# Two-layer transformer trunk with gated linear attention and differential attention

A Trainium2 kernel in Tile, and a series of changes to it. Each change is traced through the code, then its result is given.

The kernel runs a gated linear attention layer, a convolutional feed-forward block, a differential attention layer and a second feed-forward block over 1024 tokens. Float32 operands are split into an F32R high part and a remainder, and most products are summed in PSUM from three matmuls. Weights stream through the `raw` tag (four slots) into split tiles in the `u` tag (44 slots), paced by `take` and `prefetch`. Rotated keys and queries are stored to the DRAM tiles `kd` and `qd` and loaded again per head, while the main loop interleaves scores, weights, value products and the `fill` work by step. The PE, ACT and sync queues keep the order of the code, and tracked dependencies between tile accesses supply the waits.

## The inputs

The reference program's inputs, by name, type and shape:

~~~text
x: float32 [1, 1024, 1024]
attn_norm_w: float32 [2, 1024]
ffn_norm_w: float32 [2, 1024]
gla_w_qkvg: float32 [1, 1024, 3072]
gla_w_gk1: float32 [1, 1024, 16]
gla_w_gk2: float32 [1, 16, 512]
gla_b_gk: float32 [1, 512]
gla_onorm_w: float32 [1, 256]
gla_w_o: float32 [1, 1024, 1024]
kv_norm_w: float32 [1024]
w_kv: float32 [1024, 2048]
diff_w_q: float32 [1, 1024, 1024]
diff_lambda: float32 [1, 4, 64]
diff_subln_w: float32 [1, 128]
diff_w_o: float32 [1, 1024, 1024]
ffn_w_in: float32 [2, 1024, 5632]
ffn_conv_w: float32 [2, 3, 5632]
ffn_conv_b: float32 [2, 5632]
ffn_w_out: float32 [2, 2816, 1024]
final_norm_w: float32 [1024]
~~~

## The kernel

This version passes the check below. Parts that the changes do not touch are left out, as marked.

~~~python
import math
from collections import deque
from contextlib import ExitStack
import concourse.bass as bass
import concourse.tile as tile
from concourse import mybir
from concourse._compat import with_exitstack
F32 = mybir.dt.float32
F32R = mybir.dt.float32r
BF16 = mybir.dt.bfloat16
AF = mybir.ActivationFunctionType
ALU = mybir.AluOpType
AX = mybir.AxisListType
P = 128
S = 1024
D = 1024
ND = D // P
NB = S // P
HALF = 512
EPS = 1e-6
GH, GK, GV, GR = 4, 128, 256, 16
AH, HD, VD = 8, 64, 128
DFF = 2816
NF = DFF // P
NSLOT = 44
T256 = 7
WIN = 4
LASTF = 4
VGP = 4
OGP = 4
LAM_INIT = 0.8 - 0.6 * math.exp(-0.3 * 1)
NEG = -3.0e38
G_ATTN0, G_FFN0, G_FFN1, G_KV, G_ATTN1, G_FINAL = range(6)
@with_exitstack
def trunk(
    ctx: ExitStack,
    tc: tile.TileContext,
    xT: bass.AP,
    gains: bass.AP,
    gk1: bass.AP,
    gk2: bass.AP,
    bgk: bass.AP,
    onorm: bass.AP,
    w_gla: bass.AP,
    w_go: bass.AP,
    w_in: bass.AP,
    conv: bass.AP,
    w_out: bass.AP,
    w_v: bass.AP,
    w_k: bass.AP,
    w_q: bass.AP,
    lam_p: bass.AP,
    subln: bass.AP,
    w_do: bass.AP,
    cos_t: bass.AP,
    sin_t: bass.AP,
    ident_t: bass.AP,
    maskb_t: bass.AP,
    out: bass.AP,
):
    nc = tc.nc
    PE, ACT, DVE, POOL = nc.tensor, nc.scalar, nc.vector, nc.gpsimd
    const = ctx.enter_context(tc.tile_pool(name="const", bufs=1))
    up = ctx.enter_context(tc.tile_pool(name="up", bufs=NSLOT))
    sm = ctx.enter_context(tc.tile_pool(name="sm", bufs=3))
    pp = ctx.enter_context(tc.tile_pool(name="pp", bufs=8, space=bass.MemoryType.PSUM))
    dram = ctx.enter_context(tc.tile_pool(name="dram", bufs=1, space=bass.MemoryType.DRAM))
    count = [0]
    def uid(s):
        count[0] += 1
        return f"{s}_{count[0]}"
    def U(name, dt=F32):
        return up.tile([P, 1026], dt, tag="u", name=uid(name))[:, 0:1024]
    def rawtile(name):
        return up.tile([P, 1024], F32, tag="raw", name=uid(name), bufs=4)
    def PS(name):
        return pp.tile([P, 512], F32, tag="p", name=uid(name))
    def H(hf):
        return slice(hf * HALF, (hf + 1) * HALF)
    def tt(eng, o, a, b, op):
        eng.tensor_tensor(out=o, in0=a, in1=b, op=op)
    def stt(eng, o, a, s, b, op0, op1):
        eng.scalar_tensor_tensor(out=o, in0=a, scalar=s, in1=b, op0=op0, op1=op1)
    def lo_of(eng, lo, x, hi, scale=1.0):
        stt(eng, lo, x, scale, hi.bitcast(F32), ALU.mult, ALU.subtract)
    ctx.enter_context(tc.manual_schedule(engines={PE.engine, ACT.engine, nc.sync.engine}))
    ACT.preload_act_table_set("natural_log_exp_and_others")
    gains_sb = const.tile([P, 6, ND], F32, name="gains_sb")
    nc.sync.dma_start(gains_sb, gains.rearrange("p (g d) -> p g d", g=6))
    ones = const.tile([P, P], F32, name="ones")
    POOL.memset(ones, 1.0)
    nhalf = const.tile([P, NB], F32, name="nhalf")
    POOL.memset(nhalf, -0.5)
    def gain(g, d):
        return gains_sb[:, g, d:d + 1]
# ... lines 96 to 103 left out
    def plan_ffn(l):
        for i in range(NF):
            plan.append((w_in[l, i], w_in[l, NF + i], "pair"))
        for hf in range(2):
            for f in range(NF):
                plan.append((w_out[l, f], None))
    plan_ffn(0)
    def plan_v(c):
        for j in range(4):
            plan.append((w_v[c * 4 + j], (G_KV, 2 * j, 2)))
    plan_v(0)
    plan_v(1)
    for hh in range(AH):
        plan.append((w_k[hh], (G_KV, 0, 8)))
        plan.append((w_q[hh], (G_ATTN1, 0, 8)))
    for j in range(ND):
        plan.append((w_do[j], None))
    plan_ffn(1)
    loaded, ready = deque(), deque()
    nxt, pair, first = [0], [], [True]
    LOADS, AHEAD, WENG = 3, 2, DVE
    def emit_load():
        src, *g = plan[nxt[0]]
        nxt[0] += 1
        raw = rawtile("raw")
        nc.sync.dma_start(raw, src)
        if g[-1] == "pair":
            raw = raw, rawtile("raw")
            nc.sync.dma_start(raw[1], g[0])
        loaded.append((raw, g[-1]))
    def emit_split(eng=None):
        eng = eng or WENG
        if pair:
            emit_piece()
            return
        if not loaded:
            emit_load()
        raw, g = loaded.popleft()
        if g == "pair":
            pair.append(pieces(*raw, first[0]))
            first[0] = False
            emit_piece()
            return
        hi = U("wh", F32R)
        lo = U("wl", F32R)
        if g is not None:
            gi, k0, nk = g
            rv = raw.rearrange("p (k n) -> p k n", k=nk)
            gb = gains_sb[:, gi, k0:k0 + nk].unsqueeze(2).broadcast_to([P, nk, 1024 // nk])
            tt(eng, rv, rv, gb, ALU.mult)
        ACT.activation(hi, raw, AF.Copy)
        if eng is POOL:
            tt(POOL, lo, raw, hi.bitcast(F32), ALU.subtract)
        else:
            lo_of(DVE, lo, raw, hi)
        ready.append((hi, lo))
    def halves(x, name, eng=None):
        t = U(name, F32R)
        ACT.activation(t[:, H(0)], x, AF.Copy)
        if eng is POOL:
            tt(POOL, t[:, H(1)], x, t[:, H(0)].bitcast(F32), ALU.subtract)
        else:
            lo_of(DVE, t[:, H(1)], x, t[:, H(0)])
        return t
    def pieces(ra, rg, first):
# ... lines 169 to 171 left out
        tt(POOL, s1, a21, a22, ALU.add)
        tt(POOL, s2, s1, a11, ALU.subtract)
        tt(POOL, a21, a11, a21, ALU.subtract)
        yield halves(a11, "wp")
        if first:
            yield halves(a12, "wp")
        yield halves(s2, "wp")
        tt(POOL, s2, a12, s2, ALU.subtract)
        if not first:
            yield halves(a12, "wp")
# ... lines 182 to 186 left out
    def emit_piece():
        ready.append(next(pair[0]))
    def prefetch(n, eng=None):
        while len(ready) < n and (pair or loaded or nxt[0] < len(plan)):
            emit_split(eng)
        while nxt[0] < len(plan) and (not loaded if plan[nxt[0]][-1] == "pair" else
                                      len(loaded) + len(ready) < max(n, LOADS)):
            emit_load()
    def take():
        prefetch(1)
        r = ready.popleft()
        prefetch(AHEAD)
        return r
    def proj_half(w, X, hf, ps=None, ks=range(ND)):
        wh, wl = (t.rearrange("p (k n) -> p k n", k=ND) for t in w)
        o = PS("pf") if ps is None else ps
        for k in ks:
            xh, xl = X[k]
            PE.matmul(o, wh[:, k], xh[:, H(hf)], start=(k == 0), stop=False)
            PE.matmul(o, wl[:, k], xh[:, H(hf)], start=False, stop=False)
            PE.matmul(o, wh[:, k], xl[:, H(hf)], start=False, stop=(k == ND - 1))
        return o
    def proj_F(w, X):
        return [proj_half(w, X, hf) for hf in range(2)]
    def rsqrt_small(y, ssq_ps, n, width, eps=None):
        m = sm.tile([P, NB], F32, tag="rs_m", name=uid("rs_m"))[:, 0:width]
        t = sm.tile([P, NB], F32, tag="rs_t", name=uid("rs_t"))[:, 0:width]
        y0 = sm.tile([P, NB], F32, tag="rs_y", name=uid("rs_y"))[:, 0:width]
        if eps is None:
            DVE.tensor_scalar(out=m, in0=ssq_ps, scalar1=1.0 / n, scalar2=EPS, op0=ALU.mult, op1=ALU.add)
        else:
            stt(DVE, m, ssq_ps, 1.0 / n, eps, ALU.mult, ALU.add)
        tt(POOL, y0, m, nhalf[:, 0:width], ALU.pow)
# ... lines 220 to 223 left out
    def bcast_rows(col8, hf):
        ps = PS("rb")
        for b in range(4):
            c = col8[:, 4 * hf + b:4 * hf + b + 1]
            PE.matmul(ps[:, b * P:(b + 1) * P], c.broadcast_to([P, P]), ident, start=True, stop=True)
        return ps
    def split(x, scale=1.0, eng=DVE):
        xh = U("xh", F32R)
        xl = U("xl", F32R)
        ACT.activation(xh, x, AF.Copy, scale=scale)
        if eng is POOL:
            tt(POOL, xl, x, xh.bitcast(F32), ALU.subtract)
        else:
            lo_of(DVE, xl, x, xh, scale)
        return xh, xl
    class Norm:
        pool_adds = ND - 1
        def __init__(self, g=None, want_split=True):
            self.X, self.n, self.g, self.want = [], 0, g, want_split
        def add(self, x):
            d = self.n
            self.n += 1
            if self.want:
                self.X.append(split(x, scale=1.0 if self.g is None else gain(self.g, d)))
            if d == 0:
                self.acc = U("ssq")
                ACT.activation(self.acc, x, AF.Square)
            else:
                sq = U("sq")
                ACT.activation(sq, x, AF.Square)
                tt(POOL if d < self.pool_adds else DVE, self.acc, self.acc, sq, ALU.add)
        def finish1(self):
            st = PS("st")
            for b in range(NB):
                PE.matmul(st[:, b:b + 1], self.acc[:, b * P:(b + 1) * P], ones[:, 0:1], start=True, stop=True)
            self.rtok = sm.tile([P, NB], F32, tag="rtok", name=uid("rtok"), bufs=2)
            rsqrt_small(self.rtok, st[:, 0:NB], D, NB)
        def finish2(self):
            self.rbc = U("rbc")
            for hf in range(2):
                DVE.tensor_copy(self.rbc[:, H(hf)], bcast_rows(self.rtok, hf))
    class Wide(Norm):
        pool_adds = ND // 2
        def __init__(self, g, hs):
            super().__init__(g, False)
            self.hs, self.xs, self.f = hs, [], {q: [] for q in ("11", "21", "22", "t1", "t2", "t3", "t4")}
        def add(self, x):
# ... lines 271 to 277 left out
            if d < ND // 2:
                f["11"].append(halves(a, "xp"))
                tt(DVE, a, b, a, ALU.subtract)
                f["t1"].append(halves(a, "xp"))
                self.xs.append(xs)
                return
            t1, b12 = (self.xs[0][:, H(hf)] for hf in range(2))
            tt(POOL, b12, b, b12, ALU.subtract)
            f["21"].append(halves(a, "xp"))
            tt(DVE, t1, b, t1, ALU.subtract)
            f["t2"].append(halves(t1, "xp"))
            tt(DVE, a, a, t1, ALU.subtract)
            f["t3"].append(halves(b12, "xp", POOL))
            f["t4"].append(halves(a, "xp"))
            f["22"].append(halves(b, "xp", POOL))
            self.xs.pop(0)
    class Late:
        def __init__(self, g=None):
            self.g, self.X = g, []
            self.acc = U("ssq")
            self.rtok = sm.tile([P, NB], F32, tag="rtok", name=uid("rtok"), bufs=2)
            self.rbc = U("rbc")
        def add(self, d, hf, x):
            a, x = self.acc[:, H(hf)], x[:, H(hf)]
            if d == 0:
                ACT.activation(a, x, AF.Square)
            else:
                sq = U("sq")[:, H(0)]
                ACT.activation(sq, x, AF.Square)
                tt(DVE, a, a, sq, ALU.add)
            if hf == 0:
                self.X.append((U("xh", F32R), U("xl", F32R)) if self.g is None else U("hg"))
            t = self.X[d]
            if self.g is None:
                ACT.activation(t[0][:, H(hf)], x, AF.Copy)
                lo_of(DVE, t[1][:, H(hf)], x, t[0][:, H(hf)])
            else:
                ACT.activation(t[:, H(hf)], x, AF.Copy, scale=gain(self.g, d))
        def finish1(self, hf):
            st = PS("st")
            for b in range(4):
                c = hf * HALF + b * P
                PE.matmul(st[:, b:b + 1], self.acc[:, c:c + P], ones[:, 0:1], start=True, stop=True)
            rsqrt_small(self.rtok[:, 4 * hf:4 * hf + 4], st[:, 0:4], D, 4)
        def finish2(self, hf):
            DVE.tensor_copy(self.rbc[:, H(hf)], bcast_rows(self.rtok, hf))
            if self.g is None:
                return
            for d in range(ND):
                o = self.X[d][:, H(hf)]
                tt(POOL if d % 3 == 2 else DVE, o, o, self.rbc[:, H(hf)], ALU.mult)
                nc.sync.dma_start(out[d][:, H(hf)], o)
    hs = [[dram.tile([P, S], F32, name=f"hs{l}_{d}") for d in range(ND)] for l in range(2)]
    md = [[dram.tile([P, 2, S], F32, name=f"md{l}_{j}") for j in range(NF // 2)] for l in range(2)]
# ... lines 332 to 338 left out
    X = nm.X
    tps = proj_F(take(), X)
    ident = const.tile([P, P], F32, name="ident")
# ... lines 342 to 345 left out
    ACT.activation(g2h, g2raw, AF.Copy)
    lo_of(DVE, g2h[64:96], g2raw[64:96], g2h[64:96])
    bgk_sb = const.tile([P, GH], F32, name="bgk_sb")
    nc.sync.dma_start(bgk_sb, bgk)
# ... lines 350 to 353 left out
    def blocks(t):
        return t.rearrange("p (b t) -> p b t", t=P)
    class Decay:
        def __init__(self, hd):
            self.hd = hd
        def gate(self):
            bias = bgk_sb[:, self.hd:self.hd + 1]
            ab = U("ab")
            self.mn = U("mn")
            for hf in range(2):
                gp = PS("gp")
                PE.matmul(gp, g2h[:, self.hd * P:(self.hd + 1) * P], T[:, H(hf)], start=True, stop=True)
                ACT.activation(ab[:, H(hf)], gp, AF.Abs, bias=bias)
                DVE.tensor_scalar(out=self.mn[:, H(hf)], in0=gp, scalar1=bias, scalar2=0.0, op0=ALU.add, op1=ALU.min)
            ACT.activation(ab, ab, AF.Exp, scale=-1.0)
            ACT.activation(ab, ab, AF.Ln, bias=1.0)
            tt(POOL, self.mn, self.mn, ab, ALU.subtract)
        def scan(self):
            b = self.b = U("b")
            for n in range(NB):
                tk = slice(n * P, (n + 1) * P)
                DVE.tensor_tensor_scan(out=b[:, tk], data0=ones, data1=self.mn[:, tk], initial=0.0,
                                       op0=ALU.mult, op1=ALU.add)
            self.dm = U("dm")
            tt(POOL, blocks(self.dm), blocks(b), blocks(b)[:, :, 63:64].broadcast_to([P, NB, P]), ALU.subtract)
        def exps(self):
            self.ep = U("ep")
            ACT.activation(self.ep, self.dm, AF.Exp, scale=inv)
            ACT.activation(self.dm, self.dm, AF.Exp, scale=-inv)
            ACT.activation(self.b, self.b, AF.Exp, scale=inv)
            self.dec = sm.tile([P, NB], F32, tag="dec", name=uid("dec"), bufs=2)
            DVE.tensor_copy(self.dec, blocks(self.b)[:, :, P - 1])
    class Head:
        def __init__(self, hd):
            self.hd = hd
            self.V = [U("v"), U("v")]
            self.W = [U("wg"), U("wg")]
            self.og, self.a, self.ssq = {}, {}, {}
            self.st = None
        def q(self, hf):
            if hf == 0:
                self.w = take()
                self.qps = []
            self.qps.append(proj_half(self.w, X, hf))
        def q_out(self):
            self.qr = U("qr")
            for hf in range(2):
                tt(DVE, self.qr[:, H(hf)], self.qps[hf], nm.rbc[:, H(hf)], ALU.mult)
        def k(self, hf):
            if hf == 0:
                self.w = take()
                self.kps = []
            else:
                prefetch(VGP)
            self.kps.append(proj_half(self.w, X, hf))
        def k_out(self):
            self.km = U("kr")
            for hf in range(2):
                tt(DVE, self.km[:, H(hf)], self.kps[hf], nm.rbc[:, H(hf)], ALU.mult)
            del self.kps, self.qps, self.w
        def decayed(self, dk):
            self.dec = dk.dec
            tt(DVE, self.km, self.km, dk.dm, ALU.mult)
            self.qm = U("qm")
            stt(DVE, self.qm, self.qr, qscale, dk.ep, ALU.mult, ALU.mult)
            self.ke = U("ke")
            tt(POOL, blocks(self.ke), blocks(self.km), blocks(dk.ep)[:, :, P - 1:P].broadcast_to([P, NB, P]), ALU.mult)
            stt(DVE, self.qr, self.qr, qscale, dk.b, ALU.mult, ALU.mult)
            self.qi = self.qr
        def vg(self, n):
# ... lines 424 to 441 left out
            sg = sm.tile([P, GV], F32, tag="t256", name=uid("sg"), bufs=T256)
# ... lines 443 to 447 left out
        def scores(self, n):
# ... lines 449 to 453 left out
            sc = sm.tile([P, P], F32, tag="t128", name=uid("sc"), bufs=5)
            ACT.activation(sc, wk[:, 0:P], AF.Copy)
            POOL.affine_select(out=sc, in_=sc, pattern=[[1, P]], compare_op=ALU.is_ge, fill=0.0, base=0,
                               channel_multiplier=-1)
            ket = None
            if n < NB - 1:
                ket = sm.tile([P, P], F32, tag="t128", name=uid("ket"), bufs=5)
                DVE.tensor_copy(ket, wk[:, P:2 * P])
            self.a[n] = sc, ket, wk
        def outputs(self, n):
# ... lines 464 to 475 left out
            if n < NB - 1:
                s = sm.tile([P, GV], F32, tag="t256", name=uid("state"), bufs=T256)
                if n == 0:
                    DVE.tensor_copy(s, wk[:, 2 * P:4 * P])
                else:
                    stt(DVE, s, self.st, self.dec[:, n:n + 1], wk[:, 2 * P:4 * P], ALU.mult, ALU.add)
                self.st = s
            if i == 0:
                self.ssq[j] = sm.tile([P, NB], F32, tag="ossq", name=uid("ossq"), bufs=2)
            junk = sm.tile([P, GV], F32, tag="t256", name=uid("junk"), bufs=T256)
# ... lines 486 to 488 left out
        def norm(self, j):
            ro = sm.tile([P, NB], F32, tag="ro", name=uid("ro"), bufs=2)
            rsqrt_small(ro[:, 0:4], self.ssq[j][:, 0:4], GV, 4)
            for i in range(4):
                w = self.W[j][:, i * GV:(i + 1) * GV]
                ACT.activation(w, w, AF.Copy, scale=ro[:, i:i + 1])
        def turn(self, j):
            og = self.og[j] = U("og")
            for e in range(2):
                tp = PS("tp")
                for i in range(4):
                    PE.transpose(tp[:, i * P:(i + 1) * P], self.W[j][:, i * GV + e * P:i * GV + (e + 1) * P], ident)
                DVE.tensor_copy(og[:, H(e)], tp)
    od = [dram.tile([P, 2, S], F32, name=f"od{i}") for i in range(GH - 1)]
    def spill(hd, head, j):
        if hd < GH - 1:
            nc.sync.dma_start(od[hd][:, :, H(j)], head.og.pop(j).rearrange("p (e t) -> p e t", e=2))
    decs = [Decay(hd) for hd in range(GH)]
    hds = [None] * GH
    def begin(hd):
        hds[hd] = Head(hd)
    side = {}
    def after(hd, u, f, *a):
        side.setdefault(12 * hd + u, []).append((f, a))
    def gate_rank():
        tf = U("tf")
        for hf in range(2):
            tt(DVE, tf[:, H(hf)], tps[hf], nm.rbc[:, H(hf)], ALU.mult)
        ACT.activation(T, tf, AF.Copy)
        lo_of(DVE, T[32:64], tf[32:64], T[32:64])
    T = U("T", F32R)
    after(0, 1, nm.finish1)
# ... lines 521 to 525 left out
    for hd in range(GH):
        lag = 3 if hd == 0 else 0
        def call(name, *a, hd=hd):
            getattr(hds[hd], name)(*a)
# ... lines 530 to 544 left out
    O = []
    def og_load(k):
        t = rawtile("ogr")
        nc.sync.dma_start(t, od[k // 2][:, k % 2])
        O.append(split(t))
    for k in range(OGP):
        after(GH - 1, 12 - OGP + k, og_load, k)
    def run_side(u):
        for f, a in side.pop(u, ()):
            f(*a)
    for hd in range(GH):
        begin(hd)
        for u in range(12):
            if u < 2:
                hds[hd].q(u)
            elif u < 4:
                hds[hd].k(u - 2)
            else:
                hds[hd].vg(u - 4)
            run_side(12 * hd + u)
# ... lines 565 to 576 left out
    for e in range(2):
        oh, ol = U("oh", F32R), U("ol", F32R)
        for j in range(2):
            src = prev.og[j][:, H(e)]
            ACT.activation(oh[:, H(j)], src, AF.Copy)
            lo_of(DVE, ol[:, H(j)], src, oh[:, H(j)])
        O.append((oh, ol))
    for d in range(ND):
# ... lines 585 to 589 left out
        for hf in range(2):
            ps = proj_half(wos[d], O, hf, pss[d][hf], range(ND - 2 if d < 2 else 0, ND))
            tt(DVE, t[:, H(hf)], ps, t[:, H(hf)], ALU.add)
        wos[d] = None
        nf.add(t)
    del O, wos, pss, t
    cv = const.tile([P, 2, 2 * NF, 4], F32, name="cv")
    nc.sync.dma_start(cv, conv.rearrange("p (l f c) -> p l f c", l=2, c=4))
    def ffn(l, nm, g):
        nonlocal AHEAD
        F = nm.f
        up_tiles = {}
        def mid(i, n, o):
# ... lines 603 to 610 left out
            elif n == 2:
                tt(DVE, g2 if i == 0 else a1, o, a1, ALU.add)
            elif n == 3:
                tt(DVE, g1, o, a2, ALU.add)
# ... lines 615 to 617 left out
            elif n == 5:
                tt(DVE, g1, o, g1, ALU.add)
                tt(POOL, ug[:, 2:2 + S], ug[:, 2:2 + S], nm.rbc, ALU.mult)
            else:
                tt(DVE, a2, o, a2, ALU.add)
                tt(POOL, ua[:, 2:2 + S], ua[:, 2:2 + S], nm.rbc, ALU.mult)
        def product(i, n):
            if n == 0:
                ut = [up.tile([P, 1026], F32, tag="u", name=uid("u")) for _ in range(2)]
# ... lines 627 to 639 left out
        def conv_tile(f, ut):
            c = U("c")
            ACT.activation(c, ut[:, 2:2 + S], AF.Identity, scale=cv[:, l, f, 2:3], bias=cv[:, l, f, 3:4])
            stt(DVE, c, ut[:, 1:1 + S], cv[:, l, f, 1:2], c, ALU.mult, ALU.add)
            stt(DVE, c, ut[:, 0:S], cv[:, l, f, 0:1], c, ALU.mult, ALU.add)
            return c
        ca = {}
        def conv_a(i):
            ca[i] = conv_tile(i, up_tiles[i][0])
            up_tiles[i][0] = None
        def conv_g(i):
            gt = conv_tile(NF + i, up_tiles.pop(i)[1])
            ACT.activation(gt, gt, AF.Silu)
            a = ca.pop(i)
            tt(DVE, a, a, gt, ALU.mult)
            nc.sync.dma_start(md[l][i // 2][:, i % 2], a)
        acc, mp, ws, mraw = {}, {}, {}, deque()
        def load_m(q):
            r = rawtile("mr")
            hf, j = divmod(q, NF // 2)
            nc.sync.dma_start(r.rearrange("p (a t) -> p a t", a=2), md[l][j][:, :, H(hf)])
            mraw.append(r)
        def split_m(q):
            r = mraw.popleft()
            hf, j = divmod(q, NF // 2)
            for e in range(2):
                mp[hf, 2 * j + e] = halves(r[:, H(e)], "mp")
        def unit(hf, f, d):
            if d not in acc:
                acc[d] = PS("out")
            wh, wl = ws[f]
            wd = slice(d * P, (d + 1) * P)
            mh, ml = mp[hf, f][:, H(0)], mp[hf, f][:, H(1)]
            PE.matmul(acc[d], wh[:, wd], mh, start=(f == 0), stop=False)
            PE.matmul(acc[d], wl[:, wd], mh, start=False, stop=False)
            PE.matmul(acc[d], wh[:, wd], ml, start=False, stop=(f == NF - 1))
        AHEAD = WIN
        for i in range(NF):
            for n in range(7) if i else (0, 2, 1, 3, 4, 5, 6):
                if i == NF - 1:
                    AHEAD = max(2, WIN - 1 - n)
# ... lines 681 to 742 left out
    AHEAD = 2
    lp = U("lp")[:, 0:4 * HD].rearrange("p (a d) -> p a d", a=4)
    nc.sync.dma_start(lp, lam_p.rearrange("p (a d) -> p a d", a=4))
    sub_sb = const.tile([P, 1], F32, name="sub_sb")
    nc.sync.dma_start(sub_sb, subln)
    maskb = const.tile([P, P], BF16, name="maskb")
    identb = const.tile([P, P], BF16, name="identb")
# ... lines 750 to 753 left out
    X = nkv.X
    ls = sm.tile([P, 2], F32, tag="ls", name="ls", bufs=1)
    lj = U("lj")[:, 0:2 * HD].rearrange("p (a d) -> p a d", a=2)
    for j in range(2):
        tt(DVE, lj[:, j], lp[:, 2 * j], lp[:, 2 * j + 1], ALU.mult)
    DVE.tensor_reduce(out=ls, in_=lj, axis=AX.X, op=ALU.add)
    le = sm.tile([P, 2], F32, tag="le", name="le", bufs=1)
    ACT.activation(le, ls, AF.Exp)
    nlam = const.tile([P, 1], F32, name="nlam")
    tt(DVE, nlam, le[:, 1:2], le[:, 0:1], ALU.subtract)
    DVE.tensor_scalar(out=nlam, in0=nlam, scalar1=-LAM_INIT, scalar2=None, op0=ALU.add)
    sub_w = const.tile([P, 1], F32, name="sub_w")
    DVE.tensor_scalar(out=sub_w, in0=sub_sb, scalar1=1.0 - LAM_INIT, scalar2=None, op0=ALU.mult)
    vd = [dram.tile([NB, P, 512], F32, name=f"vd{c}") for c in range(2)]
    kd = [dram.tile([P, S], F32, name=f"kd{i}") for i in range(AH)]
    qd = [dram.tile([P, S], F32, name=f"qd{i}") for i in range(AH)]
    def v_block(c, n, ws):
        vp = PS("vp")
        tk = slice(n * P, (n + 1) * P)
        for k in range(ND):
            xh, xl = X[k]
            wh = ws[k // 2][0][:, H(k % 2)]
            wl = ws[k // 2][1][:, H(k % 2)]
            PE.matmul(vp, xh[:, tk], wh, start=(k == 0), stop=False)
            PE.matmul(vp, xh[:, tk], wl, start=False, stop=False)
            PE.matmul(vp, xl[:, tk], wh, start=False, stop=(k == ND - 1))
        return vp
    def v_out(c, n, vp):
        vt = U("vt")[:, 0:512]
        ACT.activation(vt, vp, AF.Copy, scale=nkv.rtok[:, n:n + 1])
        nc.sync.dma_start(vd[c][n], vt)
    vws = {}
    def v_unit(c, n):
        if n == 0:
            vws[c] = [take() for _ in range(4)]
        vp = v_block(c, n, vws[c])
        if n == NB - 1:
            del vws[c]
        return vp
    pend = []
    for c in range(2):
        for n in range(NB):
            pend.append((c, n, v_unit(c, n)))
            if n >= 4:
                prefetch(n - 3 if c == 0 else 2)
            if c == 0 and n == 0:
                nkv.finish1(1)
            if c == 0 and n == 2:
                nkv.finish2(1)
            v_out(*pend.pop(0))
    del pend
    cosr = U("cosr")
    sinr = U("sinr")
    nc.sync.dma_start(cosr, cos_t)
    nc.sync.dma_start(sinr, sin_t)
    tt(POOL, cosr, cosr, nkv.rbc, ALU.mult)
    tt(POOL, sinr, sinr, nkv.rbc, ALU.mult)
    rp, tails = {}, deque()
    def rope_end():
        while tails:
            dst, y, xw = tails.popleft()
            tt(POOL, xw, xw, sinr, ALU.mult)
            tt(POOL, y, y, xw, ALU.add)
            nc.sync.dma_start(dst, y)
    def rope_unit(dst, sc, hf, part):
        rope_end()
        if hf == 0 and part == 0:
            rp["w"] = take()
            rp["xsb"] = U("xsb")
            rp["y"] = U("y")
        xsb, y = rp["xsb"], rp["y"]
        ps = rp["ps"] = proj_half(rp["w"], X, hf, rp["ps"] if part else None, range(4 * part, 4 * part + 4))
        if part == 0:
            return
        ACT.activation(xsb[:, H(hf)], ps, AF.Copy, scale=sc)
        stt(DVE, y[:, H(hf)], ps, sc, cosr[:, H(hf)], ALU.mult, ALU.mult)
        if hf == 0:
            return
        rp.clear()
        xw = U("xw")
        for q in range(2):
            nc.sync.dma_start(xw[q * HD:(q + 1) * HD], xsb[HD - q * HD:P - q * HD])
        tails.append((dst, y, xw))
    def kq_units(hh):
        return [(rope_unit, dst, sc, hf, part) for dst, sc in ((kd[hh], 1.0), (qd[hh], HD ** -0.5))
                for hf in range(2) for part in range(2)]
    class Attn:
        def __init__(self, hh):
            self.KS, self.q, self.qb = [], [], {}
            self.p, self.ah, self.al, self.sp, self.sq = {}, {}, {}, {}, {}
            self.hh, self.raw, self.vraw = hh, deque(), deque()
        def load(self, j):
            if j < 2:
                r = U("q2")
                self.q.append(r)
            else:
                r = rawtile("st")
                (self.raw if j < 4 else self.vraw).append(r)
            if j < 4:
                src = (qd, kd)[j // 2][self.hh].rearrange("(a c r) s -> c a r s", a=2, c=2)[j % 2]
                nc.sync.dma_start(r[0:HD], src)
                nc.sync.dma_start(r[HD:P], src)
            else:
                e = (self.hh % 4) * VD
                nc.sync.dma_start(r.rearrange("p (b e) -> p b e", e=VD),
                                  vd[self.hh // 4].rearrange("b p e -> p b e")[:, :, e:e + VD])
        def k_stack(self):
            r = self.raw.popleft()
            hi = U("sh", F32R)
            ACT.activation(hi, r, AF.Copy)
            tt(POOL, hi[HD:P], r[HD:P], hi[HD:P].bitcast(F32), ALU.subtract)
            self.KS.append(hi)
        def v_split(self):
            self.vh, self.vl = split(self.vraw.popleft(), eng=POOL)
        def q_split(self, i):
            qs = slice(i * P, (i + 1) * P)
            qh = sm.tile([P, 2 * P], F32R, tag="t256", name=uid("qh"), bufs=T256)
            ql = sm.tile([P, 2 * P], F32R, tag="t256", name=uid("ql"), bufs=T256)
            for c in range(2):
                o = slice(c * P, (c + 1) * P)
                ACT.activation(qh[:, o], self.q[c][:, qs], AF.Copy)
                tt(POOL, ql[:, o], self.q[c][:, qs], qh[:, o].bitcast(F32), ALU.subtract)
            self.qb[i] = qh, ql
        def begin(self):
            self.osb = U("osb")
            self.ss = sm.tile([P, NB], F32, tag="ss", name=uid("ss"), bufs=2)
            self.s2 = sm.tile([P, NB], F32, tag="s2", name=uid("s2"), bufs=2)
        def scores(self, i):
            L = (i + 1) * P
            qh, ql = self.qb.pop(i)
            nch = 2 if L > HALF else 1
            self.sp[i] = sps = [], []
            for c in range(2):
                for t in range(nch):
                    sp = PS("sp")
                    sps[c].append(sp)
                    l = min(L - t * HALF, HALF)
                    n = max(l, 256)
                    ks = self.KS[c][:, t * HALF:t * HALF + n]
                    diag = t == nch - 1
                    PE.matmul(sp[:, 0:n], qh[:, c * P:(c + 1) * P], ks, start=True, stop=False)
                    PE.matmul(sp[:, 0:n], ql[:, c * P:(c + 1) * P], ks, start=False, stop=not diag)
                    if diag:
                        PE.matmul(sp[:, l - P:l], identb, maskb, start=False, stop=True)
        def weights(self, i):
            L = (i + 1) * P
            sps = self.sp.pop(i)
            mx = sm.tile([P, 2, 2], F32, tag="mx", name=uid("mx"))
            sums = sm.tile([P, 2, 2], F32, tag="sums", name=uid("sums"))
            if L <= HALF:
                e = U("e")
                es = [e[:, H(0)], e[:, H(1)]]
            else:
                es = [U("e"), U("e")]
            for c in range(2):
# ... lines 909 to 917 left out
        def combine(self, i):
            L = (i + 1) * P
            es, sums = self.p[i]
            if L > HALF:
                tt(DVE, sums[:, :, 0], sums[:, :, 0], sums[:, :, 1], ALU.add)
            rc = sm.tile([P, 2], F32, tag="rc", name=uid("rc"))
            DVE.reciprocal(rc[:, 0:1], sums[:, 1, 0:1])
            stt(DVE, rc[:, 1:2], sums[:, 0, 0:1], nlam, rc[:, 0:1], ALU.mult, ALU.mult)
            stt(DVE, es[0][:, 0:L], es[1][:, 0:L], rc[:, 1:2], es[0][:, 0:L], ALU.mult, ALU.add)
            stt(DVE, self.s2[:, i:i + 1], sums[:, 0, 0:1], EPS, sums[:, 0, 0:1], ALU.mult, ALU.mult)
        def turn(self, i):
# ... lines 929 to 937 left out
            for t in range((i + 4) // 4):
# ... lines 939 to 946 left out
                ACT.activation(dh, src, AF.Copy)
                lo_of(DVE, dl, src, dh)
        def values(self, p):
            pv = PS("pv")
            nk = 2 * p + 2
            ah, al = self.ah.pop(p), self.al.pop(p)
            for kb in range(nk):
                t, c0 = kb // 4, (kb % 4) * 256
                vs = slice(kb * VD, (kb + 1) * VD)
                PE.matmul(pv[:, 0:256], self.vh[:, vs], ah[t][:, c0:c0 + 256], start=(kb == 0), stop=False)
                PE.matmul(pv[:, 0:256], self.vl[:, vs], ah[t][:, c0:c0 + 256], start=False, stop=False)
                PE.matmul(pv[:, 0:256], self.vh[:, vs], al[t][:, c0:c0 + 256], start=False, stop=(kb == nk - 1))
            sq = sm.tile([P, 256], F32, tag="t256", name=uid("osq"), bufs=T256)
            ACT.activation(sq, pv[:, 0:256], AF.Square)
            ACT.activation(self.osb[:, p * 256:(p + 1) * 256], pv[:, 0:256], AF.Copy)
            self.sq[p] = sq
        def squares(self, p):
            st = PS("sv")
            sq = self.sq.pop(p)
            for j in range(2):
                PE.matmul(st[:, j:j + 1], sq[:, j * P:(j + 1) * P], ones[:, 0:1], start=True, stop=True)
            DVE.tensor_copy(self.ss[:, 2 * p:2 * p + 2], st[:, 0:2])
        def norm(self):
            self.ro = sm.tile([P, NB], F32, tag="ro", name=uid("ro"), bufs=2)
            rsqrt_small(self.ro, self.ss, VD, NB, self.s2)
        def finish(self):
            for hf in range(2):
                stt(DVE, self.osb[:, H(hf)], self.osb[:, H(hf)], sub_w, bcast_rows(self.ro, hf), ALU.mult, ALU.mult)
    osp = [dram.tile([P, S], F32, name=f"osp{i}") for i in range(AH - 2)]
    h, on, wdo = [], [], {}
    n1 = Wide(G_FFN1, hs[1])
    def residual(d):
        t = U("h")
        tt(DVE, t, X[d][0].bitcast(F32), X[d][1].bitcast(F32), ALU.add)
        X[d] = None
        h.append(t)
    osr = deque()
    def o_load(q):
        t = U("osr")
        nc.sync.dma_start(t, osp[q])
        osr.append(t)
    def o_split():
        on.append(split(osr.popleft()))
    def wo_unit(g, d, hf, ks=range(4)):
        if (g, d // 2) not in wdo:
            wdo[g, d // 2] = take() + ([None] * 4,)
        wh, wl, ops = wdo[g, d // 2]
        u = d % 2 * 2 + hf
        if ops[u] is None:
            ops[u] = PS("dwo")
        o = ops[u]
        sl = H(hf)
        for k in ks:
            wd = slice(k * 2 * P + d % 2 * P, k * 2 * P + d % 2 * P + P)
            a, b = on[4 * g + k]
            PE.matmul(o, wh[:, wd], a[:, sl], start=(k == 0), stop=False)
            PE.matmul(o, wl[:, wd], a[:, sl], start=False, stop=False)
            PE.matmul(o, wh[:, wd], b[:, sl], start=False, stop=(k == 3))
        if 3 not in ks:
            return
        tt(DVE, h[d][:, sl], o, h[d][:, sl], ALU.add)
        if hf == 1:
            if g == 1:
                n1.add(h[d])
                h[d] = None
            if d % 2 == 1:
                del wdo[g, d // 2]
            if d == ND - 1:
                on[4 * g:4 * g + 4] = [None] * 4
    steps = AH * NB
    AHEAD, LOADS = 1, 2
    heads = {0: Attn(0)}
    todo = {0: [(heads[0].load, 4)], 6: [(heads[0].load, 2), (heads[0].load, 3)], 8: [(heads[0].k_stack,)],
            9: [(heads[0].k_stack,), (heads[0].v_split,)], 10: [(heads[0].load, 0), (heads[0].load, 1)],
            14: [(heads[0].q_split, 0)], 15: [(heads[0].q_split, 1)]}
    for j, (f, *args) in enumerate(kq_units(0) + kq_units(1)):
        f(*args)
        for e, *x in todo.get(j, ()):
            e(*x)
    WENG = DVE
    fill = {s: [] for s in range(-2, steps)}
    def spread(units, s0, s1):
        n = s1 - s0 + 1
        for s in range(n):
            fill[s0 + s] += units[len(units) * s // n:len(units) * (s + 1) // n]
    spread([u for a in range(2, AH) for u in kq_units(a)], -2, 49)
    fill[49].append((rope_end,))
    spread([(residual, d) for d in range(ND)], 50, 53)
    spread([(o_load, q) for q in range(4)], 50, 51)
    spread([(o_split,) for q in range(4)], 52, 53)
    spread([(o_load, q) for q in (4, 5)], steps - 4, steps - 3)
    spread([(wo_unit, 0, d, hf) for d in range(ND) for hf in range(2)], 54, steps - 1)
    for s in range(-2, steps + 5):
        a, i = divmod(s + 2, NB)
        if a < AH:
            hd = heads[a]
            if i == 0:
                hd.begin()
            hd.scores(i)
        b, j = divmod(s - 1, NB)
        if 0 <= s - 1 < steps and j % 2 == 1:
            heads[b].values(j // 2)
        b, j = divmod(s, NB)
        if 0 <= s < steps:
            heads[b].turn(j)
        if 0 <= s + 1 < steps:
            heads[(s + 1) // NB].combine((s + 1) % NB)
        if a < AH:
            hd.weights(i)
            if i == 1 and a > 0:
                hd.v_split()
            if i < NB - 2:
                hd.q_split(i + 2)
            if a + 1 < AH:
                if i == 3:
                    heads[a + 1] = Attn(a + 1)
                    heads[a + 1].load(2)
                    heads[a + 1].load(3)
                if i == 5:
                    heads[a + 1].load(0)
                    heads[a + 1].load(1)
                if i in (5, 6):
                    heads[a + 1].k_stack()
                if i >= 6:
                    heads[a + 1].q_split(i - 6)
                if i == 7:
                    heads[a + 1].load(4)
        for f, *args in fill.pop(s, ()):
            f(*args)
        if 0 <= s - 2 < steps:
            b, j = divmod(s - 2, NB)
            if j % 2 == 1:
                heads[b].squares(j // 2)
            if j == NB - 1:
                heads[b].norm()
        if 0 <= s - 4 < steps:
            b, j = divmod(s - 4, NB)
            if j == NB - 1:
                hd = heads.pop(b)
                hd.finish()
                if b < AH - 2:
                    nc.sync.dma_start(osp[b], hd.osb)
                elif b == AH - 2:
                    last = [split(hd.osb, eng=POOL)]
                else:
                    last.append(split(hd.osb))
        if s == steps - 1:
            AHEAD, LOADS, WENG = 2, 3, DVE
            o_split()
            o_split()
            on.append(last[0])
        if s >= steps:
            for hf in range(2):
                if s < steps + 2:
                    wo_unit(1, s - steps, hf, range(3))
    on.append(last[1])
    for d in range(ND):
        for hf in range(2):
            wo_unit(1, d, hf, range(3 if d < 2 else 0, 4))
    fin = ffn(1, n1, G_FINAL)
    fin.finish1(1)
    fin.finish2(1)
def _layout(inputs):
# ... lines 1110 to 1114 left out
    def pd(v):
        return v.reshape(-1, P).T
    a["gains"] = c(np.concatenate([pd(f["attn_norm_w"][0]), pd(f["ffn_norm_w"][0]), pd(f["ffn_norm_w"][1]),
                                   pd(f["kv_norm_w"]), pd(f["attn_norm_w"][1]), pd(f["final_norm_w"])], axis=1))
    def kt(w, k0=0, nk=ND):
        return w.reshape(ND, P, -1)[k0:k0 + nk].transpose(1, 0, 2).reshape(P, -1)
# ... lines 1121 to 1141 left out
    def cols(w):
        return c(np.stack([kt(w[:, i * P:(i + 1) * P]) for i in range(w.shape[1] // P)]))
# ... lines 1144 to 1150 left out
    def rope_cols(w):
        return cols(w.reshape(D, AH, 2, 2, HD // 2).transpose(0, 1, 3, 2, 4).reshape(D, D))
    a["w_k"] = rope_cols(wkv[:, :1024])
    a["w_q"] = rope_cols(f["diff_w_q"][0])
    a["lam_p"] = c(np.broadcast_to(f["diff_lambda"][0].reshape(1, -1), (P, 4 * HD)))
    a["subln"] = c(f["diff_subln_w"][0][:, None])
    a["w_do"] = c(f["diff_w_o"][0].reshape(2, 4, P, ND // 2, 2 * P).transpose(0, 3, 2, 1, 4).reshape(ND, P, D))
    freq = (10000.0 ** (-np.arange(0, HD, 2, dtype=np.float64) / HD)).astype(np.float32)
    ang = (np.arange(S, dtype=np.float32)[None, :] * freq[:, None]).astype(np.float64)
    co = np.cos(ang).astype(np.float32)
# ... lines 1161 to 1166 left out
_INS = ["xT", "gains", "gk1", "gk2", "bgk", "onorm", "w_gla", "w_go", "w_in", "conv", "w_out", "w_v", "w_k", "w_q",
        "lam_p", "subln", "w_do", "cos_t", "sin_t", "ident_t", "maskb_t"]
def kernel(**inputs):
# ... lines 1170 to 1175 left out
    for name in _INS:
        arrays[f"in_{name}"] = a[name]
        args.append(nc.dram_tensor(f"in_{name}", a[name].shape, mybir.dt.from_np(a[name].dtype),
                                   kind="ExternalInput").ap())
    args.append(nc.dram_tensor("out_0", (ND, P, S), F32, kind="ExternalOutput").ap())
# ... lines 1181 to 1186 left out
~~~

## The check

Each version is built for the chip and then run in the instruction-level simulator with its race detector on. The run must end, and the outputs must be finite and agree with the reference within bounds. A version can fail by a data race (a PSUM bank conflict among them), a semaphore race, a deadlock, NaN or inf, wrong values, a read of memory that it has not written, or a refusal by the build. The simulator fills memory that was never written with NaN and refuses most reads of bytes that still belong to an earlier tile. Tile gives a tile its slot at its first write; tiles of one tag take their slots in the order in which the code first writes them, while other ready work may be reordered; a deadlock over slots is found when the kernel is built.

## Change 1, to the kernel above

~~~diff
--- before.py
+++ after.py
@@ -1030,7 +1030,6 @@
         for s in range(n):
             fill[s0 + s] += units[len(units) * s // n:len(units) * (s + 1) // n]
     spread([u for a in range(2, AH) for u in kq_units(a)], -2, 49)
-    fill[49].append((rope_end,))
     spread([(residual, d) for d in range(ND)], 50, 53)
     spread([(o_load, q) for q in range(4)], 50, 51)
     spread([(o_split,) for q in range(4)], 52, 53)
@@ -1062,7 +1061,7 @@
                     heads[a + 1] = Attn(a + 1)
                     heads[a + 1].load(2)
                     heads[a + 1].load(3)
-                if i == 5:
+                if i == 4:
                     heads[a + 1].load(0)
                     heads[a + 1].load(1)
                 if i in (5, 6):
~~~

The change drops the `rope_end` call appended to `fill[49]` and issues the next head's `load(0)` and `load(1)` at `i == 4` rather than `i == 5`. Two things are to be checked: whether every entry put in `tails`, the last included, is drained and stored, and whether `qd[a + 1]` is written before the loads at `i == 4` read it.

A `rope_unit` with `hf` and `part` both 1 ends in `tails.append((dst, y, xw))`, and the `rope_end()` that opens the following unit stores that entry. The 48 units of heads 2 to 7 are spread over the 52 steps -2 to 49. Unit 47, which appends `qd[7]`, lies in step 49 and is the last of the list, so with the `fill[49]` entry gone `qd[7]` is never stored. Its loads stand at step 50.

Head `a`, block `i` runs at step 8a + i - 2, so the loads of `qd[6]` (a = 5, i = 4) run at step 42. The slice `units[len(units) * s // n:len(units) * (s + 1) // n]` puts unit 39, which appends `qd[6]`, in step 41 and unit 40 in step 42. Within a step the loads precede `for f, *args in fill.pop(s, ())`.

At step 42, therefore, `load(0)` reads `qd[6]` while its entry still sits in `tails`. The store comes later in the code, so the read has no write to wait for and takes memory never written. This is met eight steps before `qd[7]`.

Verdict: it produces NaN or inf.

Result: the version produced NaN or inf.

~~~text
NonfiniteError: qd6_8456 has 65536 nan elements, 100%
~~~

## Change 2, to the kernel above

This one passes the check and is taken as given; a later change starts from it.

~~~diff
--- before.py
+++ after.py
@@ -24,7 +24,7 @@
 NF = DFF // P
 NSLOT = 44
 T256 = 7
-WIN = 4
+WIN = 6
 LASTF = 4
 VGP = 4
 OGP = 4
@@ -813,7 +813,7 @@
         while tails:
             dst, y, xw = tails.popleft()
             tt(POOL, xw, xw, sinr, ALU.mult)
-            tt(POOL, y, y, xw, ALU.add)
+            tt(DVE, y, y, xw, ALU.add)
             nc.sync.dma_start(dst, y)
     def rope_unit(dst, sc, hf, part):
         rope_end()
@@ -861,7 +861,7 @@
             r = self.raw.popleft()
             hi = U("sh", F32R)
             ACT.activation(hi, r, AF.Copy)
-            tt(POOL, hi[HD:P], r[HD:P], hi[HD:P].bitcast(F32), ALU.subtract)
+            lo_of(DVE, hi[HD:P], r[HD:P], hi[HD:P])
             self.KS.append(hi)
         def v_split(self):
             self.vh, self.vl = split(self.vraw.popleft(), eng=POOL)
@@ -1023,7 +1023,7 @@
         f(*args)
         for e, *x in todo.get(j, ()):
             e(*x)
-    WENG = DVE
+    WENG = POOL
     fill = {s: [] for s in range(-2, steps)}
     def spread(units, s0, s1):
         n = s1 - s0 + 1
~~~

## Change 3, on top of change 2

~~~diff
--- before.py
+++ after.py
@@ -808,15 +808,8 @@
     nc.sync.dma_start(sinr, sin_t)
     tt(POOL, cosr, cosr, nkv.rbc, ALU.mult)
     tt(POOL, sinr, sinr, nkv.rbc, ALU.mult)
-    rp, tails = {}, deque()
-    def rope_end():
-        while tails:
-            dst, y, xw = tails.popleft()
-            tt(POOL, xw, xw, sinr, ALU.mult)
-            tt(DVE, y, y, xw, ALU.add)
-            nc.sync.dma_start(dst, y)
+    rp = {}
     def rope_unit(dst, sc, hf, part):
-        rope_end()
         if hf == 0 and part == 0:
             rp["w"] = take()
             rp["xsb"] = U("xsb")
@@ -833,7 +826,9 @@
         xw = U("xw")
         for q in range(2):
             nc.sync.dma_start(xw[q * HD:(q + 1) * HD], xsb[HD - q * HD:P - q * HD])
-        tails.append((dst, y, xw))
+        tt(POOL, xw, xw, sinr, ALU.mult)
+        tt(DVE, y, y, xw, ALU.add)
+        nc.sync.dma_start(dst, y)
     def kq_units(hh):
         return [(rope_unit, dst, sc, hf, part) for dst, sc in ((kd[hh], 1.0), (qd[hh], HD ** -0.5))
                 for hf in range(2) for part in range(2)]
@@ -1016,8 +1011,8 @@
     steps = AH * NB
     AHEAD, LOADS = 1, 2
     heads = {0: Attn(0)}
-    todo = {0: [(heads[0].load, 4)], 6: [(heads[0].load, 2), (heads[0].load, 3)], 8: [(heads[0].k_stack,)],
-            9: [(heads[0].k_stack,), (heads[0].v_split,)], 10: [(heads[0].load, 0), (heads[0].load, 1)],
+    todo = {0: [(heads[0].load, 4)], 7: [(heads[0].load, 2), (heads[0].load, 3)], 10: [(heads[0].k_stack,)],
+            11: [(heads[0].k_stack,), (heads[0].load, 0), (heads[0].load, 1)], 9: [(heads[0].v_split,)],
             14: [(heads[0].q_split, 0)], 15: [(heads[0].q_split, 1)]}
     for j, (f, *args) in enumerate(kq_units(0) + kq_units(1)):
         f(*args)
@@ -1030,7 +1025,6 @@
         for s in range(n):
             fill[s0 + s] += units[len(units) * s // n:len(units) * (s + 1) // n]
     spread([u for a in range(2, AH) for u in kq_units(a)], -2, 49)
-    fill[49].append((rope_end,))
     spread([(residual, d) for d in range(ND)], 50, 53)
     spread([(o_load, q) for q in range(4)], 50, 51)
     spread([(o_split,) for q in range(4)], 52, 53)
@@ -1062,7 +1056,7 @@
                     heads[a + 1] = Attn(a + 1)
                     heads[a + 1].load(2)
                     heads[a + 1].load(3)
-                if i == 5:
+                if i == 4:
                     heads[a + 1].load(0)
                     heads[a + 1].load(1)
                 if i in (5, 6):
~~~

The change finishes and stores each rope result inside `rope_unit`, removing `tails` and `rope_end`, reorders head 0's `todo`, and moves later heads' `load(0)` and `load(1)` to `i == 4`. Two things are to be checked: whether the four `raw` slots suffice for head 0's loads between their new units, and whether `qd[a + 1]` is stored before the loads at `i == 4`.

Tag `raw` has `bufs=4` and serves weights as well as `st` tiles. The V loop leaves two split weights and one loaded weight; `load(4)` at unit 0 makes two `raw` tiles. With `AHEAD, LOADS = 1, 2`, the take at unit 4 splits the waiting weight and then loads another: still two. The K loads at unit 7 make four. The take at unit 8 splits the weight before loading into its slot: four again. Units 9, 10 and 11 release V and both K tiles, leaving one. `kd[0]` is stored in unit 3 and `qd[0]` in unit 7, before the loads at units 7 and 11.

The loads of `qd[b]` now run at step 8b - 6. Its store ends prelude unit 15 for b = 1, before step 2. For b = 2 to 7 the stores fall in steps 6, 15, 23, 32, 41 and 49, against loads at 10, 18, 26, 34, 42 and 50. The Trainium skill's page "DMA: Bandwidth & Descriptors" lets only a completion semaphore order two DMAs; the tracked read-after-write on `qd[b]` supplies that wait. Tag `u` holds two more tiles for one step, since head `a`'s `q2` pair is read until `q_split` at `i == 5`; the printed lines need about 39 tiles at that point, 16 of them `X`, under `NSLOT` = 44.

Verdict: it passes the check.

Result: the version passed the check.

## Change 4, to the kernel above

~~~diff
--- before.py
+++ after.py
@@ -1030,7 +1030,6 @@
         for s in range(n):
             fill[s0 + s] += units[len(units) * s // n:len(units) * (s + 1) // n]
     spread([u for a in range(2, AH) for u in kq_units(a)], -2, 49)
-    fill[49].append((rope_end,))
     spread([(residual, d) for d in range(ND)], 50, 53)
     spread([(o_load, q) for q in range(4)], 50, 51)
     spread([(o_split,) for q in range(4)], 52, 53)
~~~

The change removes the `rope_end` call that was appended to `fill[49]`, after the last rope units. Two things are to be checked: whether the slots of `y` and `xw` in tag `u` are released for the tiles written after step 49, and whether the final entry of `tails` reaches `qd[AH - 1]` before the last head's `load(0)` and `load(1)` read it.

Offset 51 of the spread takes `units[47:48]`, so unit 47, the last of the 48, runs in step 49. Its accesses to these two tiles are the second-half `stt` on `y` and two DMAs into `xw`; then comes `tails.append((dst, y, xw))`. A tile's release depends on its accessors, and all of these are issued by step 49 and wait for nothing later. Two of the `NSLOT` = 44 slots are concerned, with no instruction left outstanding on either.

An entry of `tails` is stored by the `rope_end()` that opens the next `rope_unit`. For `qd[6]`, appended by unit 39 in step 41, unit 40 does this in step 42, and the loads follow at step 43. Unit 47 has no unit after it: `fill` from step 50 holds `residual`, `o_load`, `o_split` and `wo_unit`.

So the multiply by `sinr`, the add and `nc.sync.dma_start(dst, y)` for `qd[7]` are never issued. At a = 6, i = 5, which is step 51, `load(0)` and `load(1)` read `qd[7]`, a DRAM tile without any write, which still holds the simulator's NaN fill.

Verdict: it produces NaN or inf.

Result: the version produced NaN or inf.

~~~text
NonfiniteError: qd7_8457 has 65536 nan elements, 100%
~~~

## Change 5, on top of change 3

~~~diff
--- before.py
+++ after.py
@@ -836,14 +836,14 @@
         def __init__(self, hh):
             self.KS, self.q, self.qb = [], [], {}
             self.p, self.ah, self.al, self.sp, self.sq = {}, {}, {}, {}, {}
-            self.hh, self.raw, self.vraw = hh, deque(), deque()
+            self.hh, self.raw = hh, deque()
         def load(self, j):
             if j < 2:
                 r = U("q2")
                 self.q.append(r)
             else:
                 r = rawtile("st")
-                (self.raw if j < 4 else self.vraw).append(r)
+                self.raw.append(r)
             if j < 4:
                 src = (qd, kd)[j // 2][self.hh].rearrange("(a c r) s -> c a r s", a=2, c=2)[j % 2]
                 nc.sync.dma_start(r[0:HD], src)
@@ -859,7 +859,7 @@
             lo_of(DVE, hi[HD:P], r[HD:P], hi[HD:P])
             self.KS.append(hi)
         def v_split(self):
-            self.vh, self.vl = split(self.vraw.popleft(), eng=POOL)
+            self.vh, self.vl = split(self.raw.popleft(), eng=POOL)
         def q_split(self, i):
             qs = slice(i * P, (i + 1) * P)
             qh = sm.tile([P, 2 * P], F32R, tag="t256", name=uid("qh"), bufs=T256)
@@ -1011,9 +1011,9 @@
     steps = AH * NB
     AHEAD, LOADS = 1, 2
     heads = {0: Attn(0)}
-    todo = {0: [(heads[0].load, 4)], 7: [(heads[0].load, 2), (heads[0].load, 3)], 10: [(heads[0].k_stack,)],
-            11: [(heads[0].k_stack,), (heads[0].load, 0), (heads[0].load, 1)], 9: [(heads[0].v_split,)],
-            14: [(heads[0].q_split, 0)], 15: [(heads[0].q_split, 1)]}
+    todo = {5: [(heads[0].load, 2), (heads[0].load, 3)], 7: [(heads[0].k_stack,)], 8: [(heads[0].k_stack,)],
+            9: [(heads[0].load, 0), (heads[0].load, 1)], 11: [(heads[0].load, 4)], 13: [(heads[0].q_split, 0)],
+            14: [(heads[0].q_split, 1)], 15: [(heads[0].v_split,)]}
     for j, (f, *args) in enumerate(kq_units(0) + kq_units(1)):
         f(*args)
         for e, *x in todo.get(j, ()):
~~~

The change replaces `vraw` with the single deque `raw` for K and V tiles, and reschedules head 0's loads, stacks and splits in `todo`. Two things are to be checked: whether `kd[0]` and `qd[0]` are stored before the loads at units 5 and 9 read them, and whether `k_stack` and `v_split` pop from `raw` the tiles meant for them in every head.

In the version it starts from, `rope_unit` itself ends in `nc.sync.dma_start(dst, y)`, so `kd[0]` is stored in unit 3 and `qd[0]` in unit 7. The loads now stand at units 5 and 9, each after its store in the code, and the tracked read-after-write on the DRAM tile makes each wait for completion. `q_split` at units 13 and 14 follows the Q loads. `vd[0]` was stored by `v_out` before unit 0, ahead of `load(4)` at unit 11. Tag `raw` peaks at three of four: one loaded weight and two K tiles.

Each `Attn` has its own `raw`. Head 0 appends two K tiles at unit 5 and pops them at units 7 and 8, which empties the deque; V is appended at unit 11 and popped at unit 15, before `values` first runs at step 2. Every later head appends K at `i == 3`, pops at `i` 5 and 6, appends V at `i == 7` and pops it at its own `i == 1`. V is thus always alone, and `KS[0]` and `KS[1]` come from `load(2)` and `load(3)`.

Verdict: it passes the check.

Result: the version passed the check.

## Change 6, on top of change 3

~~~diff
--- before.py
+++ after.py
@@ -836,14 +836,14 @@
         def __init__(self, hh):
             self.KS, self.q, self.qb = [], [], {}
             self.p, self.ah, self.al, self.sp, self.sq = {}, {}, {}, {}, {}
-            self.hh, self.raw, self.vraw = hh, deque(), deque()
+            self.hh, self.raw = hh, deque()
         def load(self, j):
             if j < 2:
                 r = U("q2")
                 self.q.append(r)
             else:
                 r = rawtile("st")
-                (self.raw if j < 4 else self.vraw).append(r)
+                self.raw.append(r)
             if j < 4:
                 src = (qd, kd)[j // 2][self.hh].rearrange("(a c r) s -> c a r s", a=2, c=2)[j % 2]
                 nc.sync.dma_start(r[0:HD], src)
@@ -859,7 +859,7 @@
             lo_of(DVE, hi[HD:P], r[HD:P], hi[HD:P])
             self.KS.append(hi)
         def v_split(self):
-            self.vh, self.vl = split(self.vraw.popleft(), eng=POOL)
+            self.vh, self.vl = split(self.raw.popleft(), eng=POOL)
         def q_split(self, i):
             qs = slice(i * P, (i + 1) * P)
             qh = sm.tile([P, 2 * P], F32R, tag="t256", name=uid("qh"), bufs=T256)
@@ -1011,8 +1011,8 @@
     steps = AH * NB
     AHEAD, LOADS = 1, 2
     heads = {0: Attn(0)}
-    todo = {0: [(heads[0].load, 4)], 7: [(heads[0].load, 2), (heads[0].load, 3)], 10: [(heads[0].k_stack,)],
-            11: [(heads[0].k_stack,), (heads[0].load, 0), (heads[0].load, 1)], 9: [(heads[0].v_split,)],
+    todo = {0: [(heads[0].load, 4)], 6: [(heads[0].load, 2), (heads[0].load, 3)], 8: [(heads[0].k_stack,)],
+            9: [(heads[0].k_stack,), (heads[0].v_split,)], 10: [(heads[0].load, 0), (heads[0].load, 1)],
             14: [(heads[0].q_split, 0)], 15: [(heads[0].q_split, 1)]}
     for j, (f, *args) in enumerate(kq_units(0) + kq_units(1)):
         f(*args)
~~~

The change puts K and V tiles in the single deque `raw`, dropping `vraw`, and moves head 0's K and Q loads and `k_stack` calls to earlier units in `todo`. Two things are to be checked: whether each `popleft` in `k_stack` and `v_split` returns the tile meant for it, and whether `kd[0]` and `qd[0]` are stored before the loads at units 6 and 10.

Head 0's `todo` calls `load(4)` at unit 0, then `load(2)` and `load(3)` at unit 6, and `self.raw.append(r)` now receives all three. The deque therefore holds V, K component 0, K component 1. `k_stack` at unit 8 does `r = self.raw.popleft()` and gets V. `k_stack` at unit 9 gets K component 0, and `v_split` in the same unit gets K component 1. `KS[0]` is then built from values, `KS[1]` from the wrong key component, and `vh`, `vl` from keys.

`rope_unit` stores its own result, so `kd[0]` is written in unit 3 and `qd[0]` in unit 7, ahead of the loads at units 6 and 10. That place holds.

All three tiles are `[P, 1024]` F32 and fully loaded, so shapes, waits and slots agree and the numbers stay finite. Later heads append K at `i == 3`, pop at `i` 5 and 6, and append V only at `i == 7`, so they are right. Head 0 multiplies its queries by the wrong operands, and `wo_unit` sums its result into every row of `h`.

Verdict: it gives wrong values.

Result: the version gave wrong values.

~~~text
output 0 (1, 1024, 1024): relative error 3.225e-01 (under 2e-2 is asked for); farthest at (0, 73, 375): 2.2584471702575684 for -2.5761172771453857
~~~
